# A change to a kernel

A Trainium2 kernel in Tile. Each change is traced through the code before it is run; then its result is given, and at the end why.

## The inputs

From the reference program:

~~~python
D_MODEL = 1024
BATCH = 1
SEQ = 256
DEPTH = 1
GRID_W = 64
CTX_LEN = 256
HEAD_DIM = 128
N_Q_HEADS = 8
N_KV_HEADS = 2
Q_PER_KV = N_Q_HEADS // N_KV_HEADS
Q_BLOCK = 128
ROPE_THETA = 10000.0
GLA_HEADS = 4
GLA_DK = D_MODEL // (2 * GLA_HEADS)
GLA_DV = D_MODEL // GLA_HEADS
GLA_GATE_RANK = 16
GLA_GATE_NORM = 16.0
GLA_CHUNK = 64
D_FF = 4 * D_MODEL
EPS = 1e-6
IN_SIZES = (
    N_KV_HEADS * HEAD_DIM,
    N_KV_HEADS * HEAD_DIM,
    GLA_HEADS * GLA_DK,
    GLA_HEADS * GLA_DV,
    GLA_GATE_RANK,
    GLA_GATE_RANK,
    N_Q_HEADS * HEAD_DIM,
    GLA_HEADS * GLA_DK,
    GLA_HEADS * GLA_DV,
    D_MODEL,
    D_MODEL,
)
N_CTX_GROUPS = 6
D_IN = int(sum(IN_SIZES))
IN_OFFSETS = tuple(int(o) for o in np.cumsum(IN_SIZES)[:-1])
CTX_COLS = int(sum(IN_SIZES[:N_CTX_GROUPS]))
N_MIXERS = 2
MLSTM_HEADS = 4
MLSTM_DK = 128
MLSTM_DV = D_MODEL // MLSTM_HEADS
MLSTM_CHUNK = 128
QK_WIDTH = MLSTM_HEADS * MLSTM_DK
V_WIDTH = MLSTM_HEADS * MLSTM_DV
PLE_DIM = 256
def setup_inputs(seed=0):
    out = dict(first_inputs(seed))
    for name, value in second_inputs(seed + 1).items():
        if name != "x":
            out[name + "_2"] = value
    return out
def setup_inputs(seed=0):
    import zlib
    import numpy as np
    out = dict(_drawn_inputs(seed))
    spreads = {}
    factors = {'norm1': 8.0,
     'q_norm': 39.29,
     'k_norm': 37.984,
     'b_gk_fwd': 8.0,
     'w_gk_bwd': 2.804,
     'b_gk_bwd': 8.0,
     'gla_norm': 22.524,
     'norm2': 17.589,
     'norm_ple_2': 200.0,
     'ple_gate_b_2': 200.0,
     'norm_mix_2': 44.96,
     'norm_mlp_2': 8.0,
     'mlstm_head_norm_2': 64.0,
     'p_2': 8.0,
     'mlstm_b_gates_2': 4.643,
     'ple_w_2': 8.0,
     'ple_gate_w_2': 8.0}
    for name, (base, spread) in spreads.items():
        noise = np.random.default_rng([zlib.crc32(name.encode()), seed]).standard_normal(out[name].shape)
        drawn = base * np.exp(spread * noise) if base else spread * noise
        out[name] = jnp.asarray(drawn.astype(out[name].dtype))
    for name, factor in factors.items():
        out[name] = (out[name] * factor).astype(out[name].dtype)
    return out
~~~

## The kernel

This version passes the check below. Parts that the changes do not touch are left out, as marked.

~~~python
from contextlib import ExitStack
import numpy as np
import concourse.bass as bass
import concourse.tile as tile
from concourse import mybir
from concourse._compat import with_exitstack
F32 = mybir.dt.float32
F32R = mybir.dt.float32r
AF = mybir.ActivationFunctionType
ALU = mybir.AluOpType
AX = mybir.AxisListType
PSUM = bass.MemoryType.PSUM
P = 128
D = 1024
KT = D // P
EPS = 1e-6
NEG = -1e30
LEVELS = (64, 32, 16, 8, 4, 2, 1)
C_AK, C_GK, C_GV, C_LR, C_AQ, C_GQ, C_GO, C_GA, C_GG = 0, 512, 1024, 2048, 2080, 3104, 3616, 4640, 5664
def shape_tables():
# ... lines 21 to 36 left out
    for s in LEVELS:
        mid = (tc_ // (2 * s)) * 2 * s + s
        left = tc_ < mid
        mf.append(np.where(left, (tp > tc_) & (tp < mid), (tp >= mid) & (tp <= tc_)))
        mb.append(np.where(left, (tp >= tc_) & (tp < mid), (tp >= mid) & (tp < tc_)))
        msk.append((tp // (2 * s) == tc_ // (2 * s)) & (tp // s != tc_ // s))
    mf.append(tp <= tc_)
    mb.append(tp >= tc_)
    mats = np.concatenate(mf + mb + [tp > tc_, tp < tc_], axis=1).astype(np.float32)
    masks = np.concatenate(msk, axis=1).astype(np.float32)
    return base, mats, masks
@with_exitstack
def hybrid_then_mlstm_kernel(ctx, tc, a, out):
    nc = tc.nc
# ... lines 51 to 59 stand in the diff
        return slab("s4", shape, name, dt)
    def f4(shape, name, dt=F32):
# ... lines 62 to 71 stand in the diff
    nc.gpsimd.memset(ones, 1.0)
    mhalf = cst.tile([P, 16], F32, name="mhalf")
    nc.gpsimd.memset(mhalf, -0.5)
    def rsqrt(dst, src, n, scale=1.0):
        w = src.shape[-1]
        v = small([P, w], "ms")
        k = 1.0 / (scale * scale)
        nc.vector.tensor_scalar(v, src, k / n, k * EPS, op0=ALU.mult, op1=ALU.add)
        nc.gpsimd.tensor_tensor(dst, v, mhalf[:, 0:w], op=ALU.pow)
    def row_rstd(src, name):
        ss = small([P, 2], "ss")
        for c in range(2):
            junk = s2([P, 512], "sqjunk")
# ... lines 85 to 95 left out
    def w_load(w, r0, c0, n, name):
        raw = wp.tile([P, 2, 512], F32, tag="raw", name=f"r_{name}", bufs=NB["raw"])
        dma(raw[:, :, 0:n], w[r0:r0 + 2 * P, c0:c0 + n].rearrange("(k p) f -> p k f", p=P))
        return raw
    def w_unit(w, r0, c0, n, name):
        raw = w_load(w, r0, c0, n, name)
        wh = wp.tile([P, 2, 512], F32R, tag="wh", name=f"h_{name}", bufs=NB["wh"])
        wl = wp.tile([P, 2, 512], F32R, tag="wl", name=f"l_{name}", bufs=NB["wl"])
# ... lines 104 to 122 left out
    def dense(toks, w, c0, n, name, accs=None, r0=0, ks=range(KT), first=True, last=True, by_tile=False):
        if accs is None:
            accs = [bank("A", f"a_{name}{i}") for i in range(len(toks))]
        pairs_ = [(ks[i], ks[i + 1]) for i in range(0, len(ks), 2)]
        us = [w_unit(w, r0 + P * k0, c0, n, f"{name}{k0}") for k0, _ in pairs_]
        def go(i, u):
            A, t = toks[i]
            wh, wl = us[u]
            for j, k in enumerate(pairs_[u]):
                mm3(accs[i][:, 0:n], A.lhs(0, k, t), A.lhs(1, k, t), wh[:, j, 0:n], wl[:, j, 0:n],
                    first and k == ks[0], last and k == ks[-1])
        order = [(i, u) for u in range(len(us)) for i in range(len(toks))]
        if by_tile:
            order.sort()
# ... lines 137 to 143 stand in the diff
            for f in range(nf):
                o = bs[f // 2][:, (f % 2) * 256:(f % 2) * 256 + 256]
                s = slice(f * P, f * P + P)
                for j in range(2):
                    k = 2 * u + j
                    kw = dict(skip_group_check=True)
                    nc.tensor.matmul(o, wh[:, j, s], A.all(0, k), start=k == 0 and f % 2 == 0, stop=False, **kw)
                    nc.tensor.matmul(o, wh[:, j, s], A.all(1, k), start=False, stop=False, **kw)
# ... lines 152 to 158 stand in the diff
    def to_T(src, A, t, name):
        for g in range(2):
            A.put(transposes(src[:, halfs[g]], f"{name}{g}"), 4 * g, 4, t)
    w_ada, b_ada, w_in = a["w_ada"], a["b_ada"], a["w_in"]
    vst = s2([40, P], "vst")
    dma(vst[0:8, :], a["c"].rearrange("o (k p) -> (o k) p", p=P))
    dma(vst[8:16, :], a["c_ctx"].rearrange("o (k p) -> (o k) p", p=P))
    dma(vst[16:24, :], a["norm1"].rearrange("o (k p) -> (o k) p", p=P))
    dma(vst[24:40, :], b_ada[:, 0:2048].rearrange("o (k p) -> (o k) p", p=P))
    base = cst.tile([P, 7 * P], F32, name="base")
    dma(base, a["k_base"])
# ... lines 170 to 174 left out
    def load_rows(src, name):
        ts_ = []
        for t in range(2):
            v = s4([P, D], f"{name}{t}")
# ... lines 179 to 185 stand in the diff
    n1T, badaT = vT[:, 16:24], vT[:, 24:40]
    th = small([P, 16], "th")
    nc.scalar.activation(th, vT[:, 0:16], AF.Tanh, scale=0.5)
    sc2x = small([P, 16], "sc2x")
    nc.vector.scalar_tensor_tensor(sc2x, th, 1.0, vT[:, 0:16], op0=ALU.add, op1=ALU.mult)
    silu = cst.tile([P, 16], F32, name="silu")
    nc.vector.tensor_scalar(silu, sc2x, 0.5, None, op0=ALU.mult)
    s4r = cst.tile([P, 8, 4], F32R, name="s4r")
    sv = silu.rearrange("p (v k) -> p k v", v=2)
# ... lines 195 to 197 left out
    hx, hc = Act("hx"), Act("hc")
    xs, cs = None, None
    def normalise(rows, nm):
        for t in range(2):
            r = row_rstd(rows[t], f"rs_{nm}{t}")
            nc.vector.tensor_scalar(rows[t], rows[t], r, None, op0=ALU.mult)
# ... lines 204 to 210 stand in the diff
                    k = 2 * u + j
# ... lines 212 to 218 stand in the diff
                nc.tensor.transpose(tb[:, o:o + 4], arow[:, q, j * P:j * P + P], ident[0:4, 0:4])
        md = small([P, 8, 2], f"md{hf}")
        nc.vector.tensor_reduce(md, tb[:, 0:32].rearrange("p (b v s) -> p b v s", v=2, s=2), axis=AX.X, op=ALU.add)
        shift = cst.tile([P, 4, 2], F32, name=f"shift{hf}")
        scale = cst.tile([P, 4, 2], F32, name=f"scale{hf}")
        bsl = [badaT[:, q * 8 + hf * 4:q * 8 + hf * 4 + 4].unsqueeze(2).to_broadcast([P, 4, 2]) for q in range(2)]
        nc.vector.tensor_add(shift, md[:, 0:4, :], bsl[0])
        nc.vector.tensor_add(scale, md[:, 4:8, :], bsl[1])
        n1b = n1T[:, hf * 4:hf * 4 + 4].unsqueeze(2).to_broadcast([P, 4, 2])
        nc.vector.scalar_tensor_tensor(scale, scale, 1.0, n1b, op0=ALU.add, op1=ALU.mult)
        return shift, scale
# ... lines 230 to 236 stand in the diff
                    nc.tensor.transpose(b[:, i * 256 + t * P:i * 256 + t * P + P], rows[t][:, k * P:k * P + P], ident)
            tmp = s2([P, 2, 256], "modtmp")
            for i in range(2):
                src = b[:, i * 256:i * 256 + 256]
                k = hf * 4 + j + i
                sc_, sh_ = scale[:, j + i, v:v + 1], shift[:, j + i, v:v + 1]
                nc.scalar.activation(A.all(0, k), src, AF.Identity, scale=sc_, bias=sh_)
                nc.vector.tensor_scalar(tmp[:, i, :], src, sc_, sh_, op0=ALU.mult, op1=ALU.add)
            s = slice(j, j + 2)
            nc.vector.tensor_sub(A.t[1][hf][:, s, :], tmp, A.t[0][hf][:, s, :].bitcast(F32))
# ... lines 247 to 253 left out
    xt, all4 = tok(hx), tok(hx, hc)
# ... lines 255 to 258 left out
    wlr = s2([P, KT, 64], "wlr")
    nc.gpsimd.memset(wlr, 0.0)
    for d in range(2):
        dma(wlr[:, :, 32 * d:32 * d + 16], w_in[:, C_LR + 16 * d:C_LR + 16 * d + 16].rearrange("(k p) f -> p k f", p=P))
    wlrh = s2([P, KT, 64], "wlrh", F32R)
    wlrl = s2([P, KT, 64], "wlrl", F32R)
    split(wlrh, wlrl, wlr)
    wgk = s4([65, 2, 512], "wgk")
    nc.gpsimd.memset(wgk, 0.0)
    for d, (w, b) in enumerate((("w_gk_fwd", "b_gk_fwd"), ("w_gk_bwd", "b_gk_bwd"))):
        dma(wgk[32 * d:32 * d + 16, d, :], a[w])
# ... lines 270 to 276 stand in the diff
            mm3(o, wlrh[:, k, :], wlrl[:, k, :], A.all(0, k), A.all(1, k), k == 0, k == KT - 1)
        nc.scalar.copy(lrT[0:64, v * 256:v * 256 + 256], o)
    zz = [[s4([P, 2, 512], f"zz{v}{d}") for d in range(2)] for v in range(2)]
    tt = [[s4([P, 2, 512], f"tt{v}{d}") for d in range(2)] for v in range(2)]
# ... lines 281 to 287 stand in the diff
        nc.scalar.activation(tt[v][d], tt[v][d], AF.Exp, scale=-1.0)
    for v, d in vd:
        nc.scalar.activation(tt[v][d], tt[v][d], AF.Ln, bias=1.0)
    gg = [[None, None], [None, None]]
    for v, d in vd:
        nc.vector.tensor_sub(zz[v][d], zz[v][d], tt[v][d])
        gg[v][d] = (s4([P, 2, 512], f"gh{v}{d}", F32R), s4([P, 2, 512], f"gl{v}{d}", F32R))
        split(*gg[v][d], zz[v][d])
    mats = cst.tile([P, 18, P], F32R, name="mats")
    for q in range(3):
        mraw = s4([P, 6, P], "mraw")
        dma(mraw, a["k_mats"][:, q * 768:q * 768 + 768].rearrange("p (m t) -> p m t", t=P))
        nc.scalar.copy(mats[:, q * 6:q * 6 + 6, :], mraw)
    m_f, m_b, t_f, t_b = mats[:, 0:8, :], mats[:, 8:16, :], mats[:, 16, :], mats[:, 17, :]
    onesr = cst.tile([P, P], F32R, name="onesr")
    nc.vector.tensor_copy(onesr, ones)
    masks = cst.tile([P, 7, P], mybir.dt.uint8, name="masks")
    mraw = s4([P, 7, P], "mraw")
    dma(mraw, a["k_masks"].rearrange("p (m t) -> p m t", t=P))
    nc.gpsimd.tensor_copy(masks, mraw)
    dense(all4, w_in, C_GK, 512, "gkb", accs=accgk, ks=range(4, 8), first=False)
    gk = [s4([P, 2, 512], f"gk{v}") for v in range(2)]
    for i in range(4):
        nc.scalar.copy(gk[i // 2][:, i % 2, :], accgk[i])
    gkT = s4([P, 4, 256], "gkT")
# ... lines 313 to 319 stand in the diff
        n = 0
        for m, j in terms:
            for g in gg[v][d]:
                nc.tensor.matmul(b, m, g[:, j, :], start=n == 0, stop=n == 2 * len(terms) - 1)
                n += 1
        e = s2([P, 512], f"e_{name}")
        nc.scalar.activation(e, b, AF.Exp, scale=1.0 / 16)
        nc.vector.tensor_mul(e, e, gk[v][:, t, :])
        return e
    kc = [[decayed_keys(1, d, 2, t, f"c{d}{t}") for t in range(2)] for d in range(2)]
    acc = dense(all4, w_in, C_AK, 512, "akv")
    ka = s4([P, 4, 2, P], "ka")
    va = s4([P, 4, 256], "va")
    ssk = small([P, 8], "ssk")
# ... lines 334 to 438 stand in the diff
        nc.vector.tensor_mul(c, ropec, wrow.unsqueeze(1).to_broadcast([P, 2, P]))
        sv_, rv = (z.rearrange("p t (x h f) -> p t x h f", x=2, h=2) for z in (s, ropes))
        wv = wrow.rearrange("p (x h f) -> p x h f", x=2, h=2)
        for h in range(2):
            for xx in range(2):
                nc.vector.tensor_mul(sv_[:, :, xx, h, :], rv[:, :, xx, h, :],
                                     wv[:, xx, 1 - h, :].unsqueeze(1).to_broadcast([P, 2, 32]))
        return c, s
    wqk = cst.tile([P, 2, P], F32, name="wqk")
    for i, nm in enumerate(("q_norm", "k_norm")):
        dma(wqk[:, i, :], brow(a[nm][0, :]))
# ... lines 450 to 462 left out
    for i in range(4):
        for h in range(2):
            junk = s2([P, P], "kj")
            nc.scalar.activation(junk, ka[:, i, h, :], AF.Square, accum_out=ssk[:, 2 * i + h:2 * i + h + 1])
    rsqrt(rk, ssk, P)
    kT = s4([P, 2, 512], "kT")
    for i in range(4):
        kn = ka[:, i, :, :]
        nc.vector.tensor_mul(kn, kn, rk[:, 2 * i:2 * i + 2].unsqueeze(2).to_broadcast([P, 2, P]))
        if i < 2:
            kr = s2([P, 2, P], f"kr{i}")
            rope(kr, kn, kcs, i, 2, f"k{i}")
            kn = kr
# ... lines 476 to 481 stand in the diff
    nrq = small([P, 16], "nrq")
    for c in range(2):
        acc = dense(xt, w_in, C_AQ + 512 * c, 512, f"aq{c}")
# ... lines 485 to 491 stand in the diff
    qcs = rope_tables(wqk[:, 0, :], "q")
    qT = [s4([P, 8, P], f"qT{t}") for t in range(2)]
    for t in range(2):
        for c in range(2):
            qr = s2([P, 4, P], f"qr{t}{c}")
            rope(qr, aq[t][:, 4 * c:4 * c + 4, :], qcs, t, 4, f"q{t}{c}")
            nc.scalar.copy(qT[t][:, 4 * c:4 * c + 4, :], transposes(qr.rearrange("p h d -> p (h d)"), f"qT{t}{c}"))
    atT = Act("at")
    for t in range(2):
        for g in range(2):
# ... lines 502 to 508 stand in the diff
                nc.vector.tensor_mul(mx, mx, nrq[:, i:i + 1])
                pr = s2([P, 512], f"pr{i}")
                rs = small([P, 1], f"rs{i}")
                nc.scalar.activation(pr, b, AF.Exp, scale=rq[:, i:i + 1], bias=mx, accum_out=rs)
                nc.vector.reciprocal(rs, rs)
                nc.vector.tensor_scalar(pr, pr, rs, None, op0=ALU.mult)
# ... lines 515 to 521 stand in the diff
            atT.put(b.rearrange("p (h t) -> p h t", h=4), 4 * g, 4, t)
    def modulation_row(q, alloc, name):
# ... lines 524 to 552 stand in the diff
            nc.vector.tensor_mul(wv, wv, gn.unsqueeze(1).to_broadcast([P, 2, 256]))
    glT = Act("gl")
    for t in range(2):
        for h in range(4):
            s = slice(256 * h, 256 * h + 256)
            nc.vector.scalar_tensor_tensor(og[t][:, s], og[t][:, s], rg[:, 4 * t + h:4 * t + h + 1], gw[t][:, s],
                                           op0=ALU.mult, op1=ALU.mult)
        to_T(og[t], glT, t, f"gl{t}")
    tg = []
    for nm, c0 in (("ga", C_GA), ("gg", C_GG)):
        g_ = [f4([P, D], f"t_{nm}{t}") for t in range(2)]
        for c in range(2):
            acc = dense(xt, w_in, c0 + 512 * c, 512, f"{nm}{c}")
# ... lines 566 to 572 stand in the diff
        acc = dense(tok(atT), a["w_br_attn"], 512 * c, 512, f"ba{c}")
        for t in range(2):
            nc.vector.scalar_tensor_tensor(y[t][:, halfs[c]], tg[0][t][:, halfs[c]], 1.0, acc[t], op0=ALU.add, op1=ALU.mult)
    yT = Act("yT")
    for c in range(2):
        acc = dense(tok(glT), a["w_br_gla"], 512 * c, 512, f"bg{c}", by_tile=c == 1)
        for t in range(2):
            z_ = s2([P, 512], f"yg{c}{t}")
# ... lines 581 to 588 stand in the diff
    x = load_rows(a["x"], "x")
    class Norm:
        def __init__(self, name, scale_row, shift_row=None):
            self.name, self.scale, self.shift = name, scale_row, shift_row
            self.A = Act(name)
            self.ss = [small([P, 2], f"ss_{name}{t}") for t in range(2)]
        def half(self, t, c):
            junk = s2([P, 512], "sqjunk")
            nc.scalar.activation(junk, x[t][:, halfs[c]], AF.Square, accum_out=self.ss[t][:, c:c + 1])
        def finish(self, t):
            s = small([P, 1], "ssum")
# ... lines 600 to 608 left out
    def residual_dense(A, w, name, norm, gate=None):
# ... lines 610 to 615 left out
    def add_to_x(t, c, acc, gate):
        v = x[t][:, halfs[c]]
        if gate is None:
            nc.vector.tensor_add(v, v, acc)
        else:
            z_ = s2([P, 512], "gz")
            nc.vector.tensor_mul(z_, acc, gate[:, halfs[c]])
            nc.vector.tensor_add(v, v, z_)
# ... lines 624 to 630 stand in the diff
                nc.scalar.activation(r_, bs[i], AF.Relu)
                q_ = s2([P, 512], f"{name}q{b}{i}")
                nc.scalar.activation(q_, r_, AF.Square)
                s = slice(2 * i, 2 * i + 2)
# ... lines 635 to 641 stand in the diff
                r_ = s2([P, 512], f"{name}r0{t}")
                nc.scalar.activation(r_, acc[t], AF.Relu)
                nc.scalar.activation(r_, r_, AF.Square)
                G.put(transposes(r_, f"{name}g0{t}"), 0, 4, t)
            return G
        accs = [[bank("A", f"{name}o{c}{t}") for t in range(2)] for c in range(2)]
        nxt = up_first()
        for b in range(nb):
# ... lines 650 to 656 left out
            for c, t, u in order:
                wh, wl = us[2 * c + u]
# ... lines 659 to 668 left out
    def norm_row(nm, alloc=s4):
# ... lines 670 to 675 left out
    mlp(n_h2.A, a["w_mlp1"], a["w_mlp2"], "m1", n_hm, lambda: modulation_row(5, s4, "gt2"))
    hm = n_hm.A
    wm = a["mlstm_w_in_2"]
    mv = [s4([P, D], f"mv{t}") for t in range(2)]
    def m_values(c):
        acc = dense(tok(hm), wm, 1024 + 512 * c, 512, f"mv{c}", by_tile=c == 0)
        for t in range(2):
            nc.scalar.copy(mv[t][:, halfs[c]], acc[t])
    m_values(0)
    wg = s2([P, KT, 16], "wg")
    dma(wg, wm[:, 3072:3088].rearrange("(k p) f -> p k f", p=P))
# ... lines 687 to 693 stand in the diff
        nc.tensor.matmul(gb[0:16, 0:256], wgl[:, k, :], hm.all(0, k), start=False, stop=k == KT - 1)
    gcol = small([16, 1], "gcol")
# ... lines 696 to 702 stand in the diff
    nc.vector.tensor_copy(gts, gtp[:, 0:32].rearrange("p (t g h) -> p t g h", t=2, g=4))
    lf = cst.tile([P, 2, 2, 4], F32, name="lf")
    fp = gts[:, :, 1::2, :]
    la = small([P, 2, 2, 4], "la")
    nc.scalar.activation(la, fp, AF.Abs)
    nc.scalar.activation(la, la, AF.Exp, scale=-1.0)
    nc.scalar.activation(la, la, AF.Ln, bias=1.0)
    nc.vector.scalar_tensor_tensor(lf, fp, 0.0, la, op0=ALU.min, op1=ALU.subtract)
# ... lines 711 to 717 stand in the diff
    for d in range(2):
        nc.tensor.matmul(fb[:, 16 + 4 * d:20 + 4 * d], ones, lf[:, d, d, :], start=True, stop=True)
    Fs = cst.tile([P, 24], F32, name="Fs")
    nc.vector.tensor_copy(Fs, fb[:, 0:24])
    F = Fs[:, 0:16].rearrange("p (t d h) -> p t d h", t=2, d=2)
    av_ = cst.tile([P, 2, 2, 4], F32, name="av_")
    nc.vector.tensor_sub(av_, gts[:, :, 0::2, :], F)
    M = cst.tile([P, 2, 2, 4], F32, name="M")
    dm, wst, mend = {}, {}, {}
    for first in (True, False):
        for d in range(2):
# ... lines 729 to 735 stand in the diff
            nc.vector.tensor_add(e, bv, (mask_lo, mask_up)[d].unsqueeze(1).to_broadcast([P, 4, P]))
            cm = small([P, 4], f"cm{t}{d}")
            nc.vector.tensor_reduce(cm, e, axis=AX.X, op=ALU.max)
            if first:
                nc.vector.tensor_scalar(M[:, t, d, :], cm, 0.0, None, op0=ALU.max)
                ml_ = small([P, 4], f"ml{d}")
                nc.vector.tensor_reduce(ml_, bv, axis=AX.X, op=ALU.max)
                nc.vector.tensor_scalar(ml_, ml_, 0.0, None, op0=ALU.max)
                w_ = cst.tile([P, 4], F32, name=f"wst{d}")
                nc.vector.tensor_sub(w_, av_[:, t, d, :], ml_)
                nc.scalar.activation(w_, w_, AF.Exp)
# ... lines 747 to 759 left out
    wi = cst.tile([P, 2, 4], F32, name="wi")
    for d in range(2):
        nc.vector.tensor_sub(wi[:, d, :], mend[d], M[:, 1 - d, d, :])
    nc.scalar.activation(wi, wi, AF.Exp)
    def qk_T(c0, name, sc):
        o = s4([P, 4, 256], name)
        for i, b in enumerate(dense_t(hm, wm, c0, 4, name)):
            nc.scalar.mul(o[:, 2 * i:2 * i + 2, :], b.rearrange("p (h t) -> p h t", h=2), sc)
        return o
    mkT = qk_T(512, "mkT", P ** -0.5)
    mqT = qk_T(0, "mqT", 1.0)
# ... lines 771 to 777 stand in the diff
        nc.vector.tensor_mul(kw, b.rearrange("p (h d) -> p h d", h=4), wst[d].unsqueeze(2).to_broadcast([P, 4, P]))
        s = s4([P, 4, 256], f"mS{d}")
# ... lines 780 to 786 stand in the diff
        nc.vector.tensor_copy(n_, b[:, 0:4])
        nst.append(n_)
    hr = [s4([P, D], f"hr{t}") for t in range(2)]
# ... lines 790 to 796 stand in the diff
        for d in range(2):
# ... lines 798 to 804 stand in the diff
        nc.vector.tensor_mul(di, bn[:, 0:4], wi[:, d2, :])
        nc.vector.tensor_add(den[:, d2, :], den[:, d2, :], di)
        dn = small([P, 2, 4], f"dn{t}")
        nc.vector.scalar_tensor_tensor(dn, den, -1.0, den, op0=ALU.mult, op1=ALU.max)
        nc.vector.tensor_max(dn, dn, gd[:, t, :, :])
# ... lines 810 to 816 stand in the diff
                                           op0=ALU.mult, op1=ALU.add)
            nc.tensor.transpose(b[:, h * P:h * P + P], dm[t, 0][:, h, :], ident)
        pT_ = s2([P, 512], f"mpTs{t}")
# ... lines 820 to 827 stand in the diff
                nc.tensor.matmul(b1[:, o], pT_[:, h * P:h * P + P], mv[t][:, e], start=True, stop=True)
                nc.tensor.matmul(b2[:, o], mqT[:, h, t * P:t * P + P], st[d2][:, h, :], start=True, stop=True)
            nc.scalar.copy(hr[t][:, halfs[hp]], b1)
            for h in (2 * hp, 2 * hp + 1):
                o = slice((h % 2) * 256, (h % 2) * 256 + 256)
                e = slice(h * 256, h * 256 + 256)
                nc.vector.scalar_tensor_tensor(hr[t][:, e], b2[:, o], ri[:, h:h + 1], hr[t][:, e], op0=ALU.mult, op1=ALU.add)
                junk = s2([P, 256], "hj")
                nc.scalar.activation(junk, hr[t][:, e], AF.Square, accum_out=ssm[:, h:h + 1])
        r_ = small([P, 4], f"rm{t}")
        rsqrt(r_, ssm, 256, 0.5)
# ... lines 839 to 841 left out
    for c in range(2):
        acc = dense(tok(hm), wm, 2048 + 512 * c, 512, f"mo{c}")
        for t in range(2):
            t_ = s2([P, 512], f"mth{c}{t}")
# ... lines 846 to 864 left out
    for c in range(2):
        acc = dense(tok(pA), a["ple_w_2"], 512 * c, 512, f"ple{c}", ks=range(2))
# ... lines 867 to 869 left out
    nf = norm_row("norm_final_2")
    ssf = [small([P, 2], f"ssf{t}") for t in range(2)]
    accs = [dense(tok(n_h4.A), a["ple_gate_w_2"], 512 * c, 512, f"pg{c}", by_tile=c == 1) for c in range(2)]
    for t in range(2):
        for c in range(2):
            v = x[t][:, halfs[c]]
            z_ = s2([P, 512], f"pz{c}{t}")
# ... lines 877 to 880 left out
            junk = s2([P, 512], "sqjunk")
# ... lines 882 to 918 left out
~~~

## The check

Each version is built for the chip and then run in the instruction-level simulator with its race detector on. The run must end, and the outputs must be finite and agree with the reference within bounds. A version can fail by a data race, a semaphore race, a deadlock, NaN or inf, wrong values, a read of memory that it has not written, or a refusal by the build. The simulator fills memory that was never written with NaN and refuses most reads of bytes that still belong to an earlier tile. Tile gives a tile its slot at its first write; tiles of one tag take their slots in the order in which the code first writes them, while other ready work may be reordered; a deadlock over slots is found when the kernel is built.

## Change 1, to the kernel above

~~~diff
--- before.py
+++ after.py
@@ -51,9 +51,10 @@
     cst = ctx.enter_context(tc.tile_pool(name="cst", bufs=1))
     wp = ctx.enter_context(tc.tile_pool(name="wp", bufs=5))
     sl = ctx.enter_context(tc.tile_pool(name="sl", bufs=2))
-    sm = ctx.enter_context(tc.tile_pool(name="sm", bufs=32))
+    sm = ctx.enter_context(tc.tile_pool(name="sm", bufs=64))
     ps = ctx.enter_context(tc.tile_pool(name="ps", bufs=4, space=PSUM))
-    NB = {"s4": 20, "f4": 6, "s2": 13, "raw": 4, "wh": 5, "wl": 5}
+    NB = {"s4": 22, "f4": 4, "r4": 1, "s2": 8, "f2": 3, "m2": 3, "raw": 3, "wh": 4, "wl": 4}
+    NP = {"A": 4, "S": 2, "T": 2}
     def slab(tag, shape, name, dt=F32):
         return sl.tile(shape, dt, tag=tag, name=name, bufs=NB[tag])
     def s4(shape, name, dt=F32):
@@ -62,10 +63,16 @@
         return slab("f4", shape, name, dt)
     def s2(shape, name, dt=F32):
         return slab("s2", shape, name, dt)
+    def r4(shape, name, dt=F32):
+        return slab("r4", shape, name, dt)
+    def f2(shape, name, dt=F32):
+        return slab("f2", shape, name, dt)
+    def m2(shape, name, dt=F32):
+        return slab("m2", shape, name, dt)
     def small(shape, name, dt=F32):
         return sm.tile(shape, dt, tag="sm", name=name)
     def bank(tag, name):
-        return ps.tile([P, 512], F32, tag=tag, name=name)
+        return ps.tile([P, 512], F32, tag=tag, name=name, bufs=NP[tag])
     dma = nc.sync.dma_start
     halfs = [slice(0, 512), slice(512, 1024)]
     ones = cst.tile([P, P], F32, name="ones")
@@ -137,7 +144,7 @@
         for i, u in order:
             go(i, u)
         return accs
-    def dense_t(A, w, c0, nf, name, tag="B"):
+    def dense_t(A, w, c0, nf, name, tag="A"):
         bs = [bank(tag, f"t_{name}{i}") for i in range((nf + 1) // 2)]
         for u in range(KT // 2):
             wh, wl = w_unit(w, 2 * P * u, c0, nf * P, f"{name}{u}")
@@ -152,7 +159,7 @@
                     nc.tensor.matmul(o, wl[:, j, s], A.all(0, k), start=False, stop=k == KT - 1, **kw)
         return bs
     def transposes(src, name, n=4):
-        b = bank("B", f"tr_{name}")
+        b = bank("T", f"tr_{name}")
         for j in range(n):
             nc.tensor.transpose(b[:, j * P:j * P + P], src[:, j * P:j * P + P], ident)
         return b[:, 0:n * P].rearrange("p (k t) -> p k t", k=n)
@@ -179,7 +186,7 @@
             dma(v, src[t * P:t * P + P, :])
             ts_.append(v)
         return ts_
-    vt_ps = bank("B", "vt_ps")
+    vt_ps = bank("T", "vt_ps")
     nc.tensor.transpose(vt_ps[:, 0:40], vst, ident[0:40, 0:40])
     vT = cst.tile([P, 40], F32, name="vT")
     nc.vector.tensor_copy(vT, vt_ps[:, 0:40])
@@ -204,7 +211,7 @@
     def modulation(hf):
         arow = s4([4, 2, 512], f"arow{hf}")
         for q in (1, 0):
-            acc = bank("B", f"ada{hf}{q}")
+            acc = bank("S", f"ada{hf}{q}")
             for u in range(4):
                 wh, wl = w_unit(w_ada, 256 * u, q * 1024 + hf * 512, 512, f"ada{hf}{q}{u}")
                 for j in range(2):
@@ -212,7 +219,7 @@
                     nc.tensor.matmul(acc[0:4, :], s4r[:, k, :], wh[:, j, :], start=k == 0, stop=False)
                     nc.tensor.matmul(acc[0:4, :], s4r[:, k, :], wl[:, j, :], start=False, stop=k == 7)
             nc.scalar.copy(arow[:, q, :], acc[0:4, :])
-        tb = bank("B", f"adaT{hf}")
+        tb = bank("T", f"adaT{hf}")
         for q in range(2):
             for j in range(4):
                 o = (q * 4 + j) * 4
@@ -230,7 +237,7 @@
     def modulated(rows, A, v, hf, md, nm):
         shift, scale = md
         for j in range(0, 4, 2):
-            b = bank("B", f"{nm}T{hf}{j}")
+            b = bank("T", f"{nm}T{hf}{j}")
             for i in range(2):
                 k = hf * 4 + j + i
                 for t in range(2):
@@ -270,7 +277,7 @@
         dma(wgk[64:65, d, :], a[b])
     lrT = s2([65, 512], "lrT")
     nc.gpsimd.memset(lrT[64:65, :], 1.0)
-    lps = bank("B", "lps")
+    lps = bank("S", "lps")
     for v, A in ((1, hc), (0, hx)):
         o = lps[0:64, v * 256:v * 256 + 256]
         for k in range(KT):
@@ -281,7 +288,7 @@
     vd = [(v, d) for v in (1, 0) for d in range(2)]
     for v, d in vd:
         for t in range(2):
-            b = bank("B", f"z{v}{d}{t}")
+            b = bank("S", f"z{v}{d}{t}")
             nc.tensor.matmul(b, lrT[:, v * 256 + t * P:v * 256 + t * P + P], wgk[:, d, :], start=True, stop=True)
             nc.scalar.activation(tt[v][d][:, t, :], b, AF.Abs)
             nc.vector.tensor_scalar(zz[v][d][:, t, :], b, 0.0, None, op0=ALU.min)
@@ -313,7 +320,7 @@
     for t in range(2):
         nc.scalar.copy(gkT[:, :, t * P:t * P + P], transposes(gk[0][:, t, :], f"gkT{t}"))
     def decayed_keys(v, d, tiles, t, name):
-        b = bank("B", f"ek_{name}")
+        b = bank("S", f"ek_{name}")
         terms = [((t_f, t_b)[d], t)]
         if tiles == 2 and t == d:
             terms.append((onesr, 1 - t))
@@ -334,105 +341,6 @@
     for i in range(4):
         nc.scalar.copy(ka[:, i, :, :], acc[i][:, 0:256].rearrange("p (h d) -> p h d", h=2))
         nc.scalar.copy(va[:, i, :], acc[i][:, 256:512])
-    gqT = s4([P, 4, 256], "gqT")
-    for i, b in enumerate(dense_t(hx, w_in, C_GQ, 4, "gq")):
-        nc.scalar.mul(gqT[:, 2 * i:2 * i + 2, :], b.rearrange("p (h t) -> p h t", h=2), P ** -0.5)
-    gv = [[s4([P, D], f"gv{v}{t}") for t in range(2)] for v in range(2)]
-    for c in range(2):
-        acc = dense(all4, w_in, C_GV + 512 * c, 512, f"gv{c}")
-        for i in range(4):
-            nc.scalar.copy(gv[i // 2][i % 2][:, halfs[c]], acc[i])
-    def outer(keys, vals, name):
-        bs = []
-        for hp in range(2):
-            b = bank("B", f"st_{name}{hp}")
-            for h in (2 * hp, 2 * hp + 1):
-                for i, (kk, vv) in enumerate(zip(keys, vals)):
-                    nc.tensor.matmul(b[:, (h % 2) * 256:(h % 2) * 256 + 256], kk[:, h * P:h * P + P],
-                                     vv[:, h * 256:h * 256 + 256], start=i == 0, stop=i == len(keys) - 1)
-            bs.append(b)
-        return bs
-    S = []
-    for d in range(2):
-        s = s4([P, 4, 256], f"S{d}")
-        for hp, b in enumerate(outer(kc[d], gv[1], f"c{d}")):
-            nc.scalar.copy(s[:, 2 * hp:2 * hp + 2, :], b.rearrange("p (h e) -> p h e", h=2))
-        S.append(s)
-    def decays(t, q):
-        out_ = []
-        for d, m in enumerate((m_f, m_b)):
-            xd = s4([P, 4, 256], f"X{d}_{t}{q}")
-            rhs = m[:, 2 * q:2 * q + 2, :].rearrange("p m t -> p (m t)")
-            for hp in range(2):
-                b = bank("B", f"E{d}_{t}{q}{hp}")
-                for h in (2 * hp, 2 * hp + 1):
-                    o = b[:, (h % 2) * 256:(h % 2) * 256 + 256]
-                    for i, g in enumerate(gg[0][d]):
-                        nc.tensor.matmul(o, g[:, t, h * P:h * P + P], rhs, start=i == 0, stop=i == 1)
-                nc.scalar.activation(xd[:, 2 * hp:2 * hp + 2, :], b.rearrange("p (h t) -> p h t", h=2), AF.Exp, scale=1.0 / 16)
-            out_.append(xd)
-        return out_
-    def pairs(y_, z_, name):
-        b = bank("B", f"P_{name}")
-        for h in range(4):
-            nc.tensor.matmul(b[:, h * P:h * P + P], y_[:, h, :], z_[:, h, :], start=True, stop=True)
-        return b.rearrange("p (h t) -> p h t", h=4)
-    def halves(ap, s):
-        v = ap.rearrange("p h (b w s) -> p h b w s", w=2, s=s)
-        return v[:, :, :, 0, :], v[:, :, :, 1, :]
-    og = [s4([P, D], f"og{t}") for t in range(2)]
-    ssg = small([P, 8], "ssg")
-    rg = small([P, 8], "rg")
-    def level(t, l, X, A):
-        kT_, qT_ = gkT[:, :, t * P:t * P + P], gqT[:, :, t * P:t * P + P]
-        s = LEVELS[l]
-        xf, xb = (halves(xx[:, :, (l % 2) * P:(l % 2) * P + P], s) for xx in X)
-        k2, q2 = halves(kT_, s), halves(qT_, s)
-        Y = s2([P, 4, P], f"Y{t}{l}")
-        Z = s2([P, 4, P], f"Z{t}{l}")
-        y2, z2 = halves(Y, s), halves(Z, s)
-        nc.vector.tensor_mul(y2[0], xf[0], k2[0])
-        nc.vector.tensor_mul(y2[1], xb[1], k2[1])
-        nc.vector.tensor_mul(z2[0], xb[0], q2[0])
-        nc.vector.tensor_mul(z2[1], xf[1], q2[1])
-        nc.vector.copy_predicated(A, masks[:, l, :].unsqueeze(1).to_broadcast([P, 4, P]), pairs(Y, Z, f"{t}{l}"))
-    def diagonal(t):
-        A = s2([P, 4, P], f"A{t}")
-        nc.scalar.mul(A, pairs(gkT[:, :, t * P:t * P + P], gqT[:, :, t * P:t * P + P], f"d{t}"), 2.0)
-        return A
-    Q, S1, As = {}, [None, None], [None, None]
-    for t in range(2):
-        X = decays(t, 3)
-        for d in range(2):
-            Q[d, t] = s2([P, 4, P], f"Q{d}{t}")
-            nc.vector.tensor_mul(Q[d, t], X[d][:, :, P:2 * P], gqT[:, :, t * P:t * P + P])
-        s = s4([P, 4, 256], f"S1{t}")
-        kx = decayed_keys(0, t, 1, t, f"x{t}")
-        col = 2 * P - 1 if t == 0 else P
-        for hp, b in enumerate(outer([kx], [gv[0][t]], f"x{t}")):
-            for h in (2 * hp, 2 * hp + 1):
-                nc.vector.scalar_tensor_tensor(s[:, h, :], S[t][:, h, :], X[t][:, h, col:col + 1],
-                                               b[:, (h % 2) * 256:(h % 2) * 256 + 256], op0=ALU.mult, op1=ALU.add)
-        S1[t] = s
-        As[t] = diagonal(t)
-        level(t, 6, X, As[t])
-    for t in range(2):
-        for q in range(3):
-            X = decays(t, q)
-            for l in (2 * q, 2 * q + 1):
-                level(t, l, X, As[t])
-        sf, sb = (S[0], S1[1]) if t == 0 else (S1[0], S[1])
-        for hp in range(2):
-            b = bank("B", f"og{t}{hp}")
-            for h in (2 * hp, 2 * hp + 1):
-                o = b[:, (h % 2) * 256:(h % 2) * 256 + 256]
-                nc.tensor.matmul(o, As[t][:, h, :], gv[0][t][:, h * 256:h * 256 + 256], start=True, stop=False)
-                nc.tensor.matmul(o, Q[0, t][:, h, :], sf[:, h, :], start=False, stop=False)
-                nc.tensor.matmul(o, Q[1, t][:, h, :], sb[:, h, :], start=False, stop=True)
-                junk = s2([P, 256], "ogj")
-                nc.scalar.activation(junk, o, AF.Square, accum_out=ssg[:, 4 * t + h:4 * t + h + 1])
-            nc.scalar.copy(og[t][:, halfs[hp]], b)
-    rsqrt(rg, ssg, 256, 0.5)
     def rope_tables(wrow, name):
         c = s2([P, 2, P], f"rc{name}")
         s = s2([P, 2, P], f"rs{name}")
@@ -476,6 +384,120 @@
         else:
             nc.vector.tensor_mul(kn, kn, wqk[:, 1, :].unsqueeze(1).to_broadcast([P, 2, P]))
         nc.scalar.copy(kT[:, :, i * P:i * P + P], transposes(kn.rearrange("p h d -> p (h d)"), f"kT{i}", 2))
+    gqT = s4([P, 4, 256], "gqT")
+    for i, b in enumerate(dense_t(hx, w_in, C_GQ, 4, "gq")):
+        nc.scalar.mul(gqT[:, 2 * i:2 * i + 2, :], b.rearrange("p (h t) -> p h t", h=2), P ** -0.5)
+    gv = [[s4([P, D], f"gv{v}{t}") for t in range(2)] for v in range(2)]
+    for c in range(2):
+        acc = dense(all4, w_in, C_GV + 512 * c, 512, f"gv{c}")
+        for i in range(4):
+            nc.scalar.copy(gv[i // 2][i % 2][:, halfs[c]], acc[i])
+    def outer(keys, vals, name):
+        bs = []
+        for hp in range(2):
+            b = bank("T", f"st_{name}{hp}")
+            for h in (2 * hp, 2 * hp + 1):
+                for i, (kk, vv) in enumerate(zip(keys, vals)):
+                    nc.tensor.matmul(b[:, (h % 2) * 256:(h % 2) * 256 + 256], kk[:, h * P:h * P + P],
+                                     vv[:, h * 256:h * 256 + 256], start=i == 0, stop=i == len(keys) - 1)
+            bs.append(b)
+        return bs
+    S = []
+    for d in range(2):
+        s = s4([P, 4, 256], f"S{d}")
+        for hp, b in enumerate(outer(kc[d], gv[1], f"c{d}")):
+            nc.scalar.copy(s[:, 2 * hp:2 * hp + 2, :], b.rearrange("p (h e) -> p h e", h=2))
+        S.append(s)
+    def decays(t, q):
+        out_ = []
+        for d, m in enumerate((m_f, m_b)):
+            xd = s4([P, 4, 256], f"X{d}_{t}{q}")
+            rhs = m[:, 2 * q:2 * q + 2, :].rearrange("p m t -> p (m t)")
+            for hp in range(2):
+                b = bank("S", f"E{d}_{t}{q}{hp}")
+                for h in (2 * hp, 2 * hp + 1):
+                    o = b[:, (h % 2) * 256:(h % 2) * 256 + 256]
+                    for i, g in enumerate(gg[0][d]):
+                        nc.tensor.matmul(o, g[:, t, h * P:h * P + P], rhs, start=i == 0, stop=i == 1)
+                nc.scalar.activation(xd[:, 2 * hp:2 * hp + 2, :], b.rearrange("p (h t) -> p h t", h=2), AF.Exp, scale=1.0 / 16)
+            out_.append(xd)
+        return out_
+    def pairs(y_, z_, name):
+        b = bank("T", f"P_{name}")
+        for h in range(4):
+            nc.tensor.matmul(b[:, h * P:h * P + P], y_[:, h, :], z_[:, h, :], start=True, stop=True)
+        return b.rearrange("p (h t) -> p h t", h=4)
+    def halves(ap, s):
+        v = ap.rearrange("p h (b w s) -> p h b w s", w=2, s=s)
+        return v[:, :, :, 0, :], v[:, :, :, 1, :]
+    og = [s4([P, D], f"og{t}") for t in range(2)]
+    ssg = small([P, 8], "ssg")
+    rg = small([P, 8], "rg")
+    def level(t, l, X, A):
+        kT_, qT_ = gkT[:, :, t * P:t * P + P], gqT[:, :, t * P:t * P + P]
+        s = LEVELS[l]
+        xf, xb = (halves(xx[:, :, (l % 2) * P:(l % 2) * P + P], s) for xx in X)
+        k2, q2 = halves(kT_, s), halves(qT_, s)
+        Y = s2([P, 4, P], f"Y{t}{l}")
+        Z = s2([P, 4, P], f"Z{t}{l}")
+        y2, z2 = halves(Y, s), halves(Z, s)
+        nc.vector.tensor_mul(y2[0], xf[0], k2[0])
+        nc.vector.tensor_mul(y2[1], xb[1], k2[1])
+        nc.vector.tensor_mul(z2[0], xb[0], q2[0])
+        nc.vector.tensor_mul(z2[1], xf[1], q2[1])
+        nc.vector.copy_predicated(A, masks[:, l, :].unsqueeze(1).to_broadcast([P, 4, P]), pairs(Y, Z, f"{t}{l}"))
+    def diagonal(t):
+        A = s2([P, 4, P], f"A{t}")
+        nc.scalar.mul(A, pairs(gkT[:, :, t * P:t * P + P], gqT[:, :, t * P:t * P + P], f"d{t}"), 2.0)
+        return A
+    def inter(t, Q, sf, sb):
+        for hp in range(2):
+            b = bank("T", f"oi{t}{hp}")
+            for h in (2 * hp, 2 * hp + 1):
+                o = b[:, (h % 2) * 256:(h % 2) * 256 + 256]
+                nc.tensor.matmul(o, Q[0][:, h, :], sf[:, h, :], start=True, stop=False)
+                nc.tensor.matmul(o, Q[1][:, h, :], sb[:, h, :], start=False, stop=True)
+            nc.scalar.copy(og[t][:, halfs[hp]], b)
+    def carried(d, X, dst):
+        kx = decayed_keys(0, d, 1, d, f"x{d}")
+        col = 2 * P - 1 if d == 0 else P
+        for hp, b in enumerate(outer([kx], [gv[0][d]], f"x{d}")):
+            for h in (2 * hp, 2 * hp + 1):
+                nc.vector.scalar_tensor_tensor(dst[:, h, :], S[d][:, h, :], X[d][:, h, col:col + 1],
+                                               b[:, (h % 2) * 256:(h % 2) * 256 + 256], op0=ALU.mult, op1=ALU.add)
+    As, X3, Q3 = [], [], []
+    for t in (1, 0):
+        X = decays(t, 3)
+        Q = []
+        for d in range(2):
+            Q.append(s2([P, 4, P], f"Q{d}{t}"))
+            nc.vector.tensor_mul(Q[d], X[d][:, :, P:2 * P], gqT[:, :, t * P:t * P + P])
+        A = diagonal(t)
+        level(t, 6, X, A)
+        As.insert(0, A)
+        Q3.insert(0, Q)
+        if t == 1:
+            sb1 = s4([P, 4, 256], "sb1")
+            carried(1, X, sb1)
+        else:
+            inter(0, Q3[0], S[0], sb1)
+            carried(0, X, S[0])
+            inter(1, Q3[1], S[0], S[1])
+    for t in range(2):
+        for q in range(3):
+            X = decays(t, q)
+            for l in (2 * q, 2 * q + 1):
+                level(t, l, X, As[t])
+        for hp in range(2):
+            b = bank("T", f"og{t}{hp}")
+            for h in (2 * hp, 2 * hp + 1):
+                nc.tensor.matmul(b[:, (h % 2) * 256:(h % 2) * 256 + 256], As[t][:, h, :],
+                                 gv[0][t][:, h * 256:h * 256 + 256], start=True, stop=True)
+            nc.vector.tensor_add(og[t][:, halfs[hp]], og[t][:, halfs[hp]], b)
+            for h in (2 * hp, 2 * hp + 1):
+                junk = s2([P, 256], "ogj")
+                nc.scalar.activation(junk, og[t][:, h * 256:h * 256 + 256], AF.Square, accum_out=ssg[:, 4 * t + h:4 * t + h + 1])
+    rsqrt(rg, ssg, 256, 0.5)
     aq = [f4([P, 8, P], f"aq{t}") for t in range(2)]
     ssq = small([P, 16], "ssq")
     rq = small([P, 16], "rq")
@@ -485,7 +507,7 @@
         for t in range(2):
             nc.scalar.copy(aq[t][:, 4 * c:4 * c + 4, :], acc[t].rearrange("p (h d) -> p h d", h=4))
             for h in range(4 * c, 4 * c + 4):
-                junk = s2([P, P], "kj")
+                junk = f2([P, P], "qj")
                 nc.scalar.activation(junk, aq[t][:, h, :], AF.Square, accum_out=ssq[:, 8 * t + h:8 * t + h + 1])
     rsqrt(rq, ssq, P, P ** -0.5)
     nc.vector.tensor_scalar(nrq, rq, -1.0, None, op0=ALU.mult)
@@ -502,7 +524,7 @@
             pT = [s4([P, 2, 4, P], f"pT{t}{g}{j}") for j in range(2)]
             for h in range(4 * g, 4 * g + 4):
                 i = 8 * t + h
-                b = bank("B", f"s{i}")
+                b = bank("S", f"s{i}")
                 nc.tensor.matmul(b, qT[t][:, h, :], kT[:, g, :], start=True, stop=True)
                 mx = small([P, 1], f"mx{i}")
                 nc.vector.tensor_reduce(mx, b, axis=AX.X, op=ALU.max)
@@ -515,7 +537,7 @@
                 b = transposes(pr, f"pt{i}")
                 for j in range(2):
                     nc.scalar.copy(pT[j][:, :, h % 4, :], b[:, 2 * j:2 * j + 2, :])
-            b = bank("B", f"at{t}{g}")
+            b = bank("T", f"at{t}{g}")
             for j in range(4):
                 nc.tensor.matmul(b, va[:, j, g * P:g * P + P], pT[j // 2][:, j % 2, :, :].rearrange("p h t -> p (h t)"),
                                  start=j == 0, stop=j == 3)
@@ -524,29 +546,28 @@
         row = alloc([P, D], name)
         for hf in range(2):
             c0 = 1024 * q + 512 * hf
-            acc = s2([P, 512], f"mod{q}{hf}")
-            for u in range(4):
-                raw = w_load(w_ada, 256 * u, c0, 512, f"mod{q}{hf}{u}")
-                for j in range(2):
-                    k = 2 * u + j
-                    if k == 0:
-                        nc.vector.tensor_scalar(acc, raw[:, j, :], silu[:, k:k + 1], None, op0=ALU.mult)
-                    else:
-                        nc.vector.scalar_tensor_tensor(acc, raw[:, j, :], silu[:, k:k + 1], acc, op0=ALU.mult, op1=ALU.add)
-            b = bank("B", f"modb{q}{hf}")
+            acc = row[:, halfs[hf]]
+            for k in range(KT):
+                raw = m2([P, 512], f"mr{q}{hf}{k}")
+                dma(raw, w_ada[P * k:P * k + P, c0:c0 + 512])
+                if k == 0:
+                    nc.vector.tensor_scalar(acc, raw, silu[:, k:k + 1], None, op0=ALU.mult)
+                else:
+                    nc.vector.scalar_tensor_tensor(acc, raw, silu[:, k:k + 1], acc, op0=ALU.mult, op1=ALU.add)
+            b = bank("S", f"modb{q}{hf}")
             nc.tensor.matmul(b, ones, acc, start=True, stop=True)
-            bb = s2([P, 512], f"bb{q}{hf}")
+            bb = m2([P, 512], f"bb{q}{hf}")
             dma(bb, brow(b_ada[0, c0:c0 + 512]))
-            nc.vector.tensor_add(row[:, halfs[hf]], b, bb)
+            nc.vector.tensor_add(acc, b, bb)
         return row
-    gn = s2([P, 256], "gn")
+    gn = cst.tile([P, 256], F32, name="gn")
     dma(gn, brow(a["gla_norm"][0, :]))
     gw = [f4([P, D], f"gw{t}") for t in range(2)]
     for c in range(2):
         acc = dense(xt, w_in, C_GO + 512 * c, 512, f"go{c}")
         for t in range(2):
             w_ = gw[t][:, halfs[c]]
-            t_ = s2([P, 512], f"th_go{c}{t}")
+            t_ = f2([P, 512], f"th_go{c}{t}")
             nc.scalar.activation(t_, acc[t], AF.Tanh, scale=0.5)
             nc.vector.scalar_tensor_tensor(w_, t_, 1.0, acc[t], op0=ALU.add, op1=ALU.mult)
             wv = w_.rearrange("p (h e) -> p h e", h=2)
@@ -566,7 +587,7 @@
             for t in range(2):
                 nc.scalar.activation(g_[t][:, halfs[c]], acc[t], AF.Tanh, scale=0.5)
         tg.append(g_)
-    gt1 = modulation_row(2, s4, "gt1")
+    gt1 = modulation_row(2, r4, "gt1")
     nc.vector.tensor_scalar(gt1, gt1, 0.5, None, op0=ALU.mult)
     y = [s4([P, D], f"y{t}") for t in range(2)]
     for c in range(2):
@@ -581,8 +602,8 @@
             nc.vector.scalar_tensor_tensor(z_, tg[1][t][:, halfs[c]], 1.0, acc[t], op0=ALU.add, op1=ALU.mult)
             nc.vector.tensor_add(z_, y[t][:, halfs[c]], z_)
             yT.put(transposes(z_, f"y{c}{t}"), 4 * c, 4, t)
-    sh2 = modulation_row(3, f4, "sh2")
-    sc2 = modulation_row(4, f4, "sc2")
+    sh2 = modulation_row(3, s4, "sh2")
+    sc2 = modulation_row(4, s4, "sc2")
     n2 = s4([P, D], "n2")
     dma(n2, brow(a["norm2"][0, :]))
     nc.vector.scalar_tensor_tensor(sc2, sc2, 1.0, n2, op0=ALU.add, op1=ALU.mult)
@@ -624,7 +645,7 @@
     def mlp(A, w1, w2, name, norm, gate_fn=None):
         nb = 8
         def up_t(b):
-            bs = dense_t(A, w1, 512 * b, 4, f"{name}u{b}")
+            bs = dense_t(A, w1, 512 * b, 4, f"{name}u{b}", "S")
             G = Act(f"{name}g{b}", 4)
             for i in range(2):
                 r_ = s2([P, 512], f"{name}r{b}{i}")
@@ -635,7 +656,7 @@
                 split(G.t[0][0][:, s, :], G.t[1][0][:, s, :], q_.rearrange("p (f t) -> p f t", f=2))
             return G
         def up_first():
-            acc = [bank("B", f"{name}f{t}") for t in range(2)]
+            acc = [bank("S", f"{name}f{t}") for t in range(2)]
             dense(tok(A), w1, 0, 512, f"{name}f", accs=acc, by_tile=True)
             G = Act(f"{name}g0", 4)
             for t in range(2):
@@ -687,7 +708,7 @@
     wgh = s2([P, KT, 16], "wgh", F32R)
     wgl = s2([P, KT, 16], "wgl", F32R)
     split(wgh, wgl, wg)
-    gb = bank("B", "gb")
+    gb = bank("S", "gb")
     for k in range(KT):
         nc.tensor.matmul(gb[0:16, 0:256], wgh[:, k, :], hm.all(0, k), start=k == 0, stop=False)
         nc.tensor.matmul(gb[0:16, 0:256], wgh[:, k, :], hm.all(1, k), start=False, stop=False)
@@ -696,7 +717,7 @@
     dma(gcol, a["mlstm_b_gates_2"].rearrange("o g -> g o"))
     gT_ = s2([16, 256], "gT_")
     nc.scalar.activation(gT_, gb[0:16, 0:256], AF.Identity, bias=gcol)
-    gtp = bank("B", "gtp")
+    gtp = bank("T", "gtp")
     for t in range(2):
         nc.tensor.transpose(gtp[:, 16 * t:16 * t + 16], gT_[:, t * P:t * P + P], ident[0:16, 0:16])
     gts = cst.tile([P, 2, 4, 4], F32, name="gts")
@@ -711,7 +732,7 @@
     tri = cst.tile([P, 2, P], F32, name="tri")
     nc.vector.tensor_copy(tri[:, 0, :], m_f[:, 7, :].bitcast(F32))
     nc.vector.tensor_copy(tri[:, 1, :], m_b[:, 7, :].bitcast(F32))
-    fb = bank("B", "fb")
+    fb = bank("S", "fb")
     for t in range(2):
         for d in range(2):
             nc.tensor.matmul(fb[:, (2 * t + d) * 4:(2 * t + d) * 4 + 4], tri[:, d, :], lf[:, t, d, :], start=True, stop=True)
@@ -729,7 +750,7 @@
             t = d if first else 1 - d
             dg = s2([P, 4, P], f"dg{t}{d}")
             nc.vector.tensor_mul(dg, ident.unsqueeze(1).to_broadcast([P, 4, P]), av_[:, t, d, :].unsqueeze(2).to_broadcast([P, 4, P]))
-            b = bank("B", f"bc{t}{d}")
+            b = bank("S", f"bc{t}{d}")
             nc.tensor.matmul(b, ones, dg.rearrange("p h j -> p (h j)"), start=True, stop=True)
             bv = b.rearrange("p (h j) -> p h j", h=4)
             e = s2([P, 4, P], f"D{t}{d}")
@@ -771,7 +792,7 @@
     m_values(1)
     st, nst = [], []
     for d in range(2):
-        b = bank("B", f"mk{d}")
+        b = bank("T", f"mk{d}")
         for h in range(4):
             nc.tensor.transpose(b[:, h * P:h * P + P], mkT[:, h, d * P:d * P + P], ident)
         kw = s2([P, 4, P], f"kw{d}")
@@ -780,7 +801,7 @@
         for hp, b in enumerate(outer([kw.rearrange("p h d -> p (h d)")], [mv[d]], f"m{d}")):
             nc.scalar.copy(s[:, 2 * hp:2 * hp + 2, :], b.rearrange("p (h e) -> p h e", h=2))
         st.append(s)
-        b = bank("B", f"mn{d}")
+        b = bank("S", f"mn{d}")
         for h in range(4):
             nc.tensor.matmul(b[:, h:h + 1], kw[:, h, :], ones[:, 0:1], start=True, stop=True)
         n_ = cst.tile([P, 4], F32, name=f"nst{d}")
@@ -790,7 +811,7 @@
     rm = []
     for t in range(2):
         d2 = 1 - t
-        b = bank("B", f"mSc{t}")
+        b = bank("S", f"mSc{t}")
         for h in range(4):
             nc.tensor.matmul(b[:, h * P:h * P + P], mqT[:, h, t * P:t * P + P], mkT[:, h, t * P:t * P + P], start=True, stop=True)
         den = small([P, 2, 4], f"den{t}")
@@ -798,7 +819,7 @@
             for h in range(4):
                 nc.vector.scalar_tensor_tensor(dm[t, d][:, h, :], b[:, h * P:h * P + P], 1.0, dm[t, d][:, h, :],
                                                op0=ALU.mult, op1=ALU.mult, accum_out=den[:, d, h:h + 1])
-        bn = bank("B", f"mdn{t}")
+        bn = bank("S", f"mdn{t}")
         for h in range(4):
             nc.tensor.matmul(bn[:, h:h + 1], mqT[:, h, t * P:t * P + P], nst[d2][:, h:h + 1], start=True, stop=True)
         di = small([P, 4], f"di{t}")
@@ -810,7 +831,7 @@
         nc.vector.reciprocal(dn, dn)
         ri = small([P, 4], f"ri{t}")
         nc.vector.tensor_mul(ri, dn[:, d2, :], wi[:, d2, :])
-        b = bank("B", f"mpT{t}")
+        b = bank("T", f"mpT{t}")
         for h in range(4):
             nc.vector.tensor_scalar(dm[t, 0][:, h, :], dm[t, 0][:, h, :], dn[:, 0, h:h + 1], None, op0=ALU.mult)
             nc.vector.scalar_tensor_tensor(dm[t, 0][:, h, :], dm[t, 1][:, h, :], dn[:, 1, h:h + 1], dm[t, 0][:, h, :],
@@ -820,8 +841,8 @@
         nc.scalar.copy(pT_, b)
         ssm = small([P, 4], f"ssm{t}")
         for hp in range(2):
-            b1 = bank("B", f"mo{t}{hp}")
-            b2 = bank("B", f"mi{t}{hp}")
+            b1 = bank("T", f"mo{t}{hp}")
+            b2 = bank("S", f"mi{t}{hp}")
             for h in (2 * hp, 2 * hp + 1):
                 o = slice((h % 2) * 256, (h % 2) * 256 + 256)
                 e = slice(h * 256, h * 256 + 256)
~~~

### Trace

1. Hunks in order.
 - Pools: `sm` 32 to 64; `NB` becomes s4 22, f4 4, r4 1, s2 8, f2 3, m2 3, raw 3, wh 4, wl 4. `NP` is A 4, S 2, T 2.
 - New allocators `r4`, `f2`, `m2`; `bank` passes `bufs=NP[tag]`.
 - Every printed `"B"` becomes A, S or T; `dense_t` defaults to A, and `mlp` passes S.
 - The GLA block moves behind the kT loop and is rewritten: `inter`, `carried`, `sb1`, t in (1, 0), intra-chunk result added to `og`.
 - `qj` and `th_go` go to f2; `modulation_row` accumulates in `row` with m2 loads; `gn` goes to cst; `gt1` to r4; `sh2`, `sc2` to s4.

2. Space. A [P, 1024] F32 slot is 4 KiB per partition and a [P, 512] slot 2 KiB. s4 +8, f4 -8, r4 +4, s2 -10, f2 +6, m2 +6, raw -4, wh -4, wl -4, gn +1, and `sm` about +2 at 64 bytes per slot. The sum is about -3 KiB, so SBUF does not grow. PSUM is 4+2+2 = 8 banks, all that the Trainium skill gives a partition.

3. Can `bank` meet a missing key? `NP` has no "B". Every printed call now names A, S or T; calls in left-out lines are not seen and the notice says the changes do not touch them.

4. A-banks. `accgk` holds four A banks between the two halves of the gk product. The work in between is `modulation` (S and T), `modulated` (T), `lps` (S), `z..` (S), none of it A. `dense_t(hx, w_in, C_GQ...)` takes two A banks after ka/va have been copied out. In `mlp`, `accs` holds four A banks, while `up_t` takes two S banks and `up_first` two S banks plus T for its transposes. No A request comes while A is full in the printed lines.

5. T-banks. `outer` fills two T banks before either is read. For S: st_c00, st_c01, then two scalar copies, and st_c10 takes the first freed. In `carried`, `decayed_keys` uses S and the two banks are read by `scalar_tensor_tensor`. In mLSTM, `mk` is consumed by `kw` before `outer` asks for T. `mSc` and `bn` fill S and are both read before `b2` needs S, while `b1` is T. No cycle.

6. s2 with 8 slots, K part. The four `e_c..` tiles now live until `outer(kc[d], gv[1], ...)`, behind the rope of k. Add `c`, `s` of `kcs` (6), then `kr` (7). One slot is left for temporaries of `rope`. Its body is left out; one temporary makes 8 and fits, two at once would not. The diff does not touch it, so this stays a residual risk. `kj` is released by its Square before `kr0` is written. `ropec` and `ropes` are defined in left-out lines; `k_base` of 7*P columns fits ident, two masks and two 2*P tables, which would put them in cst.

7. s2, GLA part. The kc tiles die at S. t=1: Q01, Q11, A1 make 3; Y16, Z16 make 5; after `pairs` they leave; `e_x1` makes 4. t=0: Q00, Q10, A0 bring it to 6, and Y06, Z06 to exactly 8. Does that last pair need a ninth? `copy_predicated(A, ..., pairs(Y, Z, ...))` reads Y and Z on TensorE only, and everything they await (X, gkT, gqT) is s4. So 8 suffices. `inter(0...)` then frees two before `e_x0` is needed. In the main loop A0 and A1 stay with Y and Z: two levels can overlap at 6.

8. s4 with 22 slots, taking `Act` as four 4 KiB tiles (its class is left out). At zz/tt: hx 4, hc 4, zz 4, tt 4, wgk 1 = 17, then each gh/gl pair follows one zz/tt pair, which is freed. After kc: hx 4, hc 4, gg[0] 4, gk[0], gkT = 14; ka, va, kT 17; ka dies at kT, 16; gqT 17; gv adds 4 = 21. hc dies with the gv product (17), S adds 2 (19), gv[1] dies (17).

9. Continuing: X of t=1 19, sb1 20. The t=0 X waits at worst for the t=1 X, whose readers are Q, `level` and `carried(1)`, all issued earlier and independent of it; 20 again after that turnover. og0 makes 21. After `carried(0)` X and gk[0] go; og1 fits. Main loop: hx 4, gg 4, gkT, gqT, va, kT, gv 2, og 2 = 16, plus two pairs of X = 20.

10. f4 with 4 slots: `aq` two, dead after the q rope; `gw` two, dead once `og` is scaled; then `t_ga` and `t_gg` use four, the first writes following gw's release. sh2, sc2 are moved away. r4 has one user, `gt1`. In the residual part, yT 4, x 2, sh2, sc2, n2 and a Norm's 4 stay near 13 of s4.

11. wh/wl with 4 slots. `dense` builds four units and with `by_tile` needs all four until the last tile: exactly 4. The next product's units wait for matmuls already able to run. In `mlp`, `us[2 * c + u]` also spans four units; how they interleave with `up_t` is in left-out lines. Even if `up_t` units came after them, the second-layer matmuls need only the previous G and `accs`, so they are ready work.

12. GLA values. Old t=0 used (S[0], S1[1]), t=1 (S1[0], S[1]). New: `carried(1, X, sb1)` with X from decays(1,3), col P, keys `decayed_keys(0, 1, 1, 1)`: S1[1]. `inter(0, Q3[0], S[0], sb1)` reads S[0] before `carried(0, X, S[0])` overwrites it, and Tile tracks that write-after-read. col 255 and X of t=0 give S1[0]. `inter(1, Q3[1], S[0], S[1])` then matches. `insert(0, ...)` over t=1, 0 gives index equal to t.

13. Could a `start` in a shared bank erase a sum? In `inter` h0 has its start and stop matmuls before h1 starts; the Trainium skill's PSUM page says `first_mm` clears bits over the bank but not data, so h0's finished half remains. `og` is written whole by scalar.copy for each half, then `tensor_add(og, og, b)` has one PSUM input, and Square reads the sum.

14. `modulation_row`. k=0 writes acc before k=1..7 read it; row P*k+p pairs with `silu[:, k]`, as the old 256u+128j+p did. `ones` matmul reads acc, and `tensor_add(acc, b, bb)` overwrites it after b, which depends on that read. m2 rotates: raws, then bb, each freed by one vector instruction. `gn` is loaded before its first multiply.

15. Remaining names: `outer` is still defined before mLSTM; `xt`, `rk`, `kcs` precede their uses; `X3` is unused. mLSTM s2: dg, e and perhaps four retained D tiles come to at most about 6.

16. Weighing. Among the tight counts are s2 at 8 (t=0 `level`) and s4 at 21, and both close. The riskiest new access is the in-place update of S[0], closed by `inter(0, Q3[0], S[0], sb1)` standing before it. No fault is found in the printed lines; the forecast is a pass, with a slot deadlock through unseen rope or mLSTM temporaries as the main remaining risk.

Verdict before the run: it passes the check (chance of passing: 77 in 100).

### Result

The version passed the check.

## Why change 1 passed

A near version deadlocked:

~~~text
DeadlockException: Deadlock detected!
Tile modb50_5383 (needed by I-5384, InstMatmult from kernel.py::558) is waiting for a slot of tag 'A' of pool 'ps' (bufs=4); all of that tag's slots are held by m1o00_3730, m1o01_3731, m1o10_3732, m1o11_3733.
Tile h_mkT0_5697 (needed by I-5699, InstTensorCopy from kernel.py::99) is waiting for a slot of tag 'wh' of pool 'wp' (bufs=4); all of that tag's slots are held by h_mv00_5491, h_mv02_5497, h_mv04_5503, h_mv06_5509.
Tile r_mkT3_5785 (needed by I-5786, InstDMACopy from kernel.py::105) is waiting for a slot of tag 'raw' of pool 'wp' (bufs=3); all of that tag's slots are held by r_mkT0_5695, r_mkT1_5725, r_mkT2_5755.
[cut]
~~~

From that version to this one:

~~~diff
--- before.py
+++ after.py
@@ -555,5 +555,5 @@
                 else:
                     nc.vector.scalar_tensor_tensor(acc, raw, silu[:, k:k + 1], acc, op0=ALU.mult, op1=ALU.add)
-            b = bank("A", f"modb{q}{hf}")
+            b = bank("S", f"modb{q}{hf}")
             nc.tensor.matmul(b, ones, acc, start=True, stop=True)
             bb = m2([P, 512], f"bb{q}{hf}")
~~~

The place that could most easily have broken is the PSUM tag of `modulation_row`. `mlp` takes all four A banks with `accs = [[bank("A", f"{name}o{c}{t}") ...`, and its `gate_fn` is `lambda: modulation_row(5, s4, "gt2")`, so a row is built around that product. The line that keeps it right is `b = bank("S", f"modb{q}{hf}")`: the `ones` matmul then draws on the two S banks, which `up_t` and `up_first` also use, rather than on the accumulators' four.

The near version differs in that one line, with `bank("A", ...)`. Its message says `modb50_5383` waits for tag 'A', all four slots held by `m1o00_3730` to `m1o11_3733`. Likely the four banks are read only with the gate row, which needs `modb50`, so neither side can go on; the place of the `gate_fn` call is left out. The waits on `h_mkT0_5697` and `r_mkT3_5785` are likely consequences, since that later work stands behind the stuck product.

The rule, that a tile waits while all `bufs` slots of its tag are held, is given by the message. Tile found this while building, so nothing reached a chip.

The trace in hindsight. The forecast was right, but the deciding risk was barely closed. Step 4 covers A banks in `mlp` with "No A request comes while A is full in the printed lines"; that is true here, yet it never names `modulation_row(5, s4, "gt2")`, the request that the near version put on A. Step 14 checks that function's values and m2 rotation without its bank.

Step 10's "yT 4, x 2, sh2, sc2, n2 and a Norm's 4 stay near 13 of s4" recounts to 13 under its stated assumption about `Act`. 

Steps 6, 8, 11 and 15 rested on left-out lines: rope temporaries, the size of `Act`, the order in `mlp`, the mLSTM tiles. The pass settles that these slots suffice in the build.

To carry over. When PSUM tags are split into fixed counts, follow each callback that runs while an accumulator group holds every bank of its tag, and check that the banks it needs come from another tag.
